# A change to a kernel

A Trainium2 kernel in Tile for eight cores. Each change is traced through the code before it is run; then its result is given, and at the end why.

## The inputs

From the reference program:

~~~python
D_MODEL = 1024
BATCH = 1
SEQ = 256
DEPTH = 2
CHUNK = 64
Q_BLOCK = 128
ATTN_HEADS = 4
ATTN_WIDTH = D_MODEL // 2
ATTN_HEAD_DIM = ATTN_WIDTH // (2 * ATTN_HEADS)
POOL_WINDOWS = (2, 4, 8, 16)
POOL_GROUPS = len(POOL_WINDOWS)
POOL_WIDTH = D_MODEL // 4
POOL_GROUP_DIM = POOL_WIDTH // POOL_GROUPS
LRU_WIDTH = D_MODEL // 4
LRU_BLOCKS = 4
LRU_BLOCK_DIM = LRU_WIDTH // LRU_BLOCKS
LRU_C = 8.0
CONV_WIDTH = 4
MIX_WIDTH = ATTN_WIDTH + POOL_WIDTH + LRU_WIDTH
IN_WIDTH = 3 * ATTN_WIDTH + POOL_WIDTH + 2 * LRU_WIDTH
IN_SPLITS = (ATTN_WIDTH, 2 * ATTN_WIDTH, 3 * ATTN_WIDTH,
             3 * ATTN_WIDTH + POOL_WIDTH, 3 * ATTN_WIDTH + POOL_WIDTH + LRU_WIDTH)
D_FF = ((8 * D_MODEL // 3 + 127) // 128) * 128
N_EXPERTS = 8
TOP_K = 2
MOE_BLOCK = 256
LN_EPS = 1e-5
HEAD_NORM_EPS = 1e-5
kernel_name = 'hybrid_diffattn_pool_rglru_moe_deepnorm'
~~~

## The kernel

This version passes the check below. Parts that the changes do not touch are left out, as marked.

~~~python
import math
import concourse.tile as tile
import concourse.bass as bass
from concourse import mybir
A8 = ("core_a", "core_b", "hbm")
BF = mybir.dt.bfloat16
F32 = mybir.dt.float32
I32 = mybir.dt.int32
ACT = mybir.ActivationFunctionType
ALU = mybir.AluOpType
AX = mybir.AxisListType
GROUPS = [list(range(8))]
ALPHA = 4.0 ** 0.25
LN_EPS = 1e-5
NEG = -1.0e30
def input_shard_spec():
    return {
# ... lines 18 to 20 left out
        "ffn_w_down": (None, A8, None),
# ... lines 22 to 25 left out
def kernel(tc, ins, outs):
    nc = tc.nc
    v, s, g, pe = nc.vector, nc.scalar, nc.gpsimd, nc.tensor
    pid = nc.partition_id()
    ab = pid // 5 + pid // 6 + pid // 7
    a_ = pid // 4
    grp = pid % 4
    def bcast(ap, n, axis=1):
        return ap
    import contextlib
    es = contextlib.ExitStack()
    with es:
        cst = es.enter_context(tc.sbuf_pool(name="cst", bufs=1))
# ... lines 39 to 45 stand in the diff
        s.preload_act_table_set("natural_log_exp_and_others")
        x_tok = act.tile([128, 2, 1024], BF, name="x_tok", tag="tok")
        for i in range(2):
            s.dma_start(out=x_tok[:, i, :], in_=ins["x"][0, 128 * i:128 * i + 128, :])
# ... lines 50 to 100 stand in the diff
        msrc = {n: ins[n][0, 0].rearrange("(k p) f -> p k f", p=128) for n in ("moe_w_gate", "moe_w_up", "moe_w_down")}
        dsrc = msrc["moe_w_down"]
        bulk = []
        for c in range(11):
            sl = slice(256 * c, 256 * c + 256)
            bulk.append((mg[:, :, sl], msrc["moe_w_gate"][:, :, sl]))
            bulk.append((mu[:, :, sl], msrc["moe_w_up"][:, :, sl]))
# ... lines 108 to 123 stand in the diff
        ident = cst.tile([128, 128], BF, name="ident")
        v.tensor_copy(out=ident[:], in_=identf[:])
        onesf = cst.tile([128, 128], F32, name="onesf")
        v.memset(onesf[:], 1.0)
        ones = cst.tile([128, 128], BF, name="ones")
        v.memset(ones[:], 1.0)
        triu = cst.tile([128, 128], BF, name="triu")
        v.memset(triu[:], 1.0)
        g.affine_select(out=triu[:], in_=triu[:], pattern=[[1, 128]], base=0, channel_multiplier=-1, compare_op=ALU.is_gt, fill=0.0)
        iota_c = cst.tile([128, 128], F32, name="iota_c")
        g.iota(iota_c[:], pattern=[[1, 128]], base=0, channel_multiplier=0, allow_small_or_imprecise_dtypes=True)
        qz = cst.tile([128, 2, 256], BF, name="qz")
        v.memset(qz[:], 0.0)
        mrow = cst.tile([128, 128], BF, name="mrow")
        v.memset(mrow[:], 0.0)
        v.memset(mrow[0:1, 0:64], 1.0)
        nrow = cst.tile([128, 128], BF, name="nrow")
# ... lines 141 to 145 left out
        win = cst.tile([128, 1], F32, name="win")
        v.tensor_copy(out=win[:], in_=wtab[:, bass.ds(grp, 1)])
        dmat = tmp.tile([128, 2, 256], F32, name="dmat", tag="ex", bufs=2)
        g.iota(dmat[:], pattern=[[-128, 2], [1, 256]], base=0, channel_multiplier=-1, allow_small_or_imprecise_dtypes=True)
        tcnt = tmp.tile([128, 256], F32, name="tcnt", tag="f256", bufs=8)
# ... lines 151 to 153 left out
        qmat = cst.tile([128, 2, 256], BF, name="qmat")
        for i in range(2):
            b1 = tmp.tile([128, 256], F32, name="b1", tag="f256", bufs=8)
            v.tensor_scalar(out=b1[:], in0=dmat[:, i, :], scalar1=win[:], scalar2=None, op0=ALU.is_lt)
            v.scalar_tensor_tensor(out=b1[:], in0=dmat[:, i, :], scalar=0.0, in1=b1[:], op0=ALU.is_ge, op1=ALU.mult)
            v.tensor_tensor(out=b1[:], in0=b1[:], in1=tcnt[:], op=ALU.mult)
            v.scalar_tensor_tensor(out=qmat[:, i, :], in0=dmat[:, i, :], scalar=0.0, in1=b1[:], op0=ALU.is_equal, op1=ALU.subtract)
        epsc = cst.tile([128, 1], F32, name="epsc")
        v.memset(epsc[:], 1e-5)
        onec = cst.tile([128, 1], F32, name="onec")
# ... lines 164 to 173 stand in the diff
        drv = cst.tile([128, 16], F32, name="drv")
        lamc = par[0:64, LAM:LAM + 2]
        e_ = cst.tile([64, 8], F32, name="e_")
        v.tensor_scalar(out=e_[:, 0:2], in0=lamc, scalar1=-1.0, scalar2=None, op0=ALU.mult)
        v.tensor_tensor(out=e_[:, 2:4], in0=e_[:, 0:2], in1=lamc, op=ALU.min)
        s.activation(out=e_[:, 2:4], in_=e_[:, 2:4], func=ACT.Exp)
        u_ = cst.tile([64, 8], F32, name="u_")
        v.tensor_scalar(out=u_[:, 0:2], in0=e_[:, 2:4], scalar1=1.0, scalar2=None, op0=ALU.add)
        v.tensor_scalar(out=u_[:, 2:4], in0=u_[:, 0:2], scalar1=-1.0, scalar2=None, op0=ALU.add)
        v.tensor_scalar(out=u_[:, 4:6], in0=u_[:, 2:4], scalar1=0.0, scalar2=None, op0=ALU.is_equal)
        s.activation(out=u_[:, 6:8], in_=u_[:, 0:2], func=ACT.Ln)
        v.tensor_tensor(out=u_[:, 6:8], in0=u_[:, 6:8], in1=u_[:, 4:6], op=ALU.add)
        v.tensor_tensor(out=u_[:, 2:4], in0=u_[:, 2:4], in1=u_[:, 4:6], op=ALU.add)
        v.reciprocal(out=u_[:, 2:4], in_=u_[:, 2:4])
        v.tensor_tensor(out=u_[:, 6:8], in0=u_[:, 6:8], in1=u_[:, 2:4], op=ALU.mult)
        v.tensor_tensor(out=u_[:, 6:8], in0=u_[:, 6:8], in1=e_[:, 2:4], op=ALU.mult)
        v.tensor_scalar(out=e_[:, 0:2], in0=e_[:, 0:2], scalar1=0.0, scalar2=None, op0=ALU.max)
# ... lines 191 to 197 stand in the diff
            v.tensor_scalar(out=drv[:, 10 + l:11 + l], in0=P(SUB + l), scalar1=1.0 - linit[l], scalar2=None, op0=ALU.mult)
        lsum = cst.tile([128, 2, 2], F32, name="lsum")
        lpr = tmp.tile([128, 2, 2, 64], F32, name="lpr", tag="f256", bufs=8)
        lv = lam_in[:].rearrange("p l (a b) d -> p l a b d", b=2)
        for l in range(2):
            v.tensor_tensor(out=lpr[:, l], in0=lv[:, l, :, 0, :], in1=lv[:, l, :, 1, :], op=ALU.mult)
        v.tensor_reduce(out=lsum[:], in_=lpr[:], axis=AX.X, op=ALU.add)
# ... lines 205 to 219 stand in the diff
            M = w.shape[2]
            p = bank()
            for k in range(8):
                pe.matmul(p[0:2, 0:M], gcol[:, n, k, :], w[:, k, :], start=(k == 0), stop=(k == 7))
# ... lines 224 to 241 stand in the diff
                inc = cc.remote_dma_broadcast_einops(out, in_, remote_sem=r, repeat="R p f -> S p R f")
                cc.wait_inc(r, inc, acquire=[out])
        def alltoall(out, in_, name):
            with tc.collective(replica_groups=GROUPS, shared_outs=[out], sems=1, stream=name) as cc:
                (r,) = cc.sems
                inc = cc.remote_dma_broadcast_einops(out, in_, remote_sem=r, rearrange="R P S F -> S P R F")
                cc.wait_inc(r, inc, acquire=[out])
        def norm_stats(z, name, residual=None):
            sp = bank()
            zsq = tmp.tile([128, 256], BF, name="zsq", tag="sq", bufs=2)
            s.activation(out=zsq[:], in_=z, func=ACT.Square)
            for i in range(2):
                pe.matmul(sp[:, i:i + 1], z[:, 128 * i:128 * i + 128], ones[:, 0:1], start=True, stop=True)
                pe.matmul(sp[:, 2 + i:3 + i], zsq[:, 128 * i:128 * i + 128], ones[:, 0:1], start=True, stop=True)
            s4 = tmp.tile([128, 4], F32, name="s4l")
# ... lines 257 to 262 stand in the diff
            v.tensor_reduce(out=st[:, 0:4], in_=sall[:].rearrange("p r c -> p c r"), axis=AX.X, op=ALU.add)
            v.tensor_scalar(out=st[:, 4:8], in0=st[:, 0:4], scalar1=1.0 / 1024, scalar2=None, op0=ALU.mult)
            v.tensor_tensor(out=st[:, 8:10], in0=st[:, 4:6], in1=st[:, 4:6], op=ALU.mult)
            v.scalar_tensor_tensor(out=st[:, 10:12], in0=st[:, 6:8], scalar=LN_EPS, in1=st[:, 8:10], op0=ALU.add, op1=ALU.subtract)
            s.activation(out=st[:, 12:14], in_=st[:, 10:12], func=ACT.Ln)
            s.activation(out=st[:, 6:8], in_=st[:, 12:14], func=ACT.Exp, scale=-0.5)
            return st
        def stat_rows(st, name, mean_too=True):
            cb = tmp.tile([128, 2, 2], BF, name="cb")
            v.tensor_copy(out=cb[:, :, 0], in_=st[:, 4:6])
            s.activation(out=cb[:, :, 1], in_=st[:, 12:14], func=ACT.Exp, scale=0.5)
            rp = bank(BF)
            for i in range(2):
                pe.transpose(rp[0:2, 128 * i:128 * i + 128], cb[:, i, :], ident[:])
            v.tensor_copy(out=srow[0:2, :], in_=rp[0:2, 0:256])
            if not mean_too:
                return None
            bp = bank()
            mb = act.tile([128, 512], F32, name=f"mb_{name}", tag="mb", bufs=1)
            for j in (2, 3, 0, 1):
                dg = tmp.tile([128, 128], F32, name="dg", bufs=2)
                v.tensor_scalar(out=dg[:], in0=identf[:], scalar1=st[:, 4 + j:5 + j], scalar2=None, op0=ALU.mult)
                pe.matmul(bp[:, 128 * j:128 * j + 128], onesf[:], dg[:], start=True, stop=True)
                if j == 3:
                    s.copy(out=mb[:, 256:512], in_=bp[:, 256:512])
            s.copy(out=mb[:, 0:256], in_=bp[:, 0:256])
            return mb
        def residual(z, mb, n, name):
            r = act.tile([128, 256], F32, name=f"res_{name}", tag="res", bufs=1)
            g.tensor_tensor(out=r[:], in0=z[:], in1=mb[:, 0:256], op=ALU.subtract)
            g.tensor_tensor(out=r[:], in0=r[:], in1=mb[:, 256:512], op=ALU.mult)
            g.tensor_scalar(out=r[:], in0=r[:], scalar1=aown[:, 2 * n:2 * n + 1], scalar2=aown[:, 2 * n + 1:2 * n + 2], op0=ALU.mult, op1=ALU.add)
            return r
        def exchange_z(z, name):
# ... lines 297 to 314 stand in the diff
                n = c1 - c0
                for i in range(2):
                    for k in range(8):
# ... lines 318 to 326 stand in the diff
                    v.tensor_copy(out=kT[:], in_=kp[:, 0:256])
                else:
                    v.tensor_tensor(out=kT[:], in0=kp[:, 0:256], in1=rb, op=ALU.mult)
                    rq = tmp.tile([128, 4], F32, name="rq")
                    v.tensor_scalar(out=rq[:, 0:2], in0=st[:, 6:8], scalar1=0.125, scalar2=None, op0=ALU.mult)
                    v.tensor_scalar(out=rq[:, 2:4], in0=st[:, 6:8], scalar1=-0.125, scalar2=None, op0=ALU.mult)
                s.copy(out=qz[0:64, 0, :], in_=qp[0:64, 0:256])
                v.tensor_copy(out=qz[64:128, 1, :], in_=qp[64:128, 0:256])
                order = (1, 0)
                sps, mxs, exs, pTs = {}, {}, {}, {}
                for b in order:
                    ke = 128 * (b + 1)
                    sp = bank()
# ... lines 340 to 343 left out
                proj_tok(vp, 2, 0, 128)
# ... lines 345 to 362 left out
                for b in order:
# ... lines 364 to 368 left out
                    tp = bank()
# ... lines 370 to 378 left out
                op_ = bank()
                rm = tmp.tile([128, 8], F32, name="rm", tag="mx")
                on = tmp.tile([128, 256], BF, name="on", tag="pd", bufs=2)
                sq = tmp.tile([128, 256], BF, name="sq", tag="sq", bufs=2)
                for b in order:
# ... lines 384 to 386 left out
                for b in order:
                    ob = op_[:, 128 * b:128 * b + 128]
                    s.activation(out=sq[:, 128 * b:128 * b + 128], in_=ob, func=ACT.Square, accum_out=rm[:, b:b + 1])
                v.tensor_copy(out=on[:], in_=op_[:, 0:256])
                s.activation(out=rm[:, 2:4], in_=rm[:, 0:2], func=ACT.Ln, scale=1.0 / 128, bias=epsc[:])
                s.activation(out=rm[:, 4:6], in_=rm[:, 2:4], func=ACT.Exp, scale=-0.5)
                tp = bank()
                for b in range(2):
                    dg2 = tmp.tile([128, 128], BF, name="dg2", bufs=2)
                    v.tensor_scalar(out=dg2[:], in0=ident[:], scalar1=rm[:, 4 + b:5 + b], scalar2=None, op0=ALU.mult)
# ... lines 397 to 455 stand in the diff
                s.activation(out=x2[:], in_=x2[:], func=ACT.Exp, scale=-1.0)
                g.tensor_tensor(out=x2[:], in0=x2[:], in1=xg[:], op=ALU.mult)
                v.tensor_tensor(out=yT[0:64, :], in0=hh[:], in1=x2[:], op=ALU.mult)
                ut = act.tile([128, 2, 64], BF, name="mix_ut")
                for i in range(2):
                    if stats is None:
                        s.copy(out=ut[:, i, :], in_=up[:, 64 * i:64 * i + 64])
                    else:
                        s.activation(out=ut[:, i, :], in_=up[:, 64 * i:64 * i + 64], func=ACT.Copy, scale=st[:, 6 + i:7 + i])
                pp = bank()
                for i in range(2):
                    pe.matmul(pp[0:64, 0:256], ut[:, i, :], qmat[:, i, :], start=(i == 0), stop=(i == 1))
                pT = act.tile([64, 256], BF, name="mix_ppT")
                s.copy(out=pT[:], in_=pp[0:64, 0:256])
                p2 = bank()
                pe.matmul(p2[64:128, 0:256], lruw[:, l, 2, :], pT[:], start=True, stop=True)
                s.activation(out=yT[64:128, :], in_=p2[64:128, 0:256], func=ACT.Copy, scale=drv[64:128, 8 + l:9 + l])
            return yT
# ... lines 474 to 489 stand in the diff
        zall = exchange_z(z, "a0")
        sall = norm_stats(z[:], "a0")
        FM = (128, 128, 96)
        gps = [bank() for _ in range(3)]
        firsts = []
        for f in range(3):
# ... lines 496 to 502 stand in the diff
        for f in range(3):
            M = FM[f]
            pe.matmul(gps[f][0:M, 0:256], csr[:, 128 * f:128 * f + M], srow[:], start=False, stop=True)
        srs = []
        for f in range(3):
            M = FM[f]
            gs = tmp.tile([128, 260], F32, name="gs", tag="f256", bufs=8)[0:M, 0:256]
            v.tensor_tensor(out=gs, in0=gps[f][0:M, 0:256], in1=rb[0:M, :], op=ALU.mult)
            t = tmp.tile([128, 260], F32, name="t", tag="f256", bufs=8)[0:M, 0:256]
            v.tensor_scalar(out=t, in0=gs, scalar1=-44.0, scalar2=None, op0=ALU.max)
            s.activation(out=t, in_=t, func=ACT.Exp, scale=-1.0)
            s.activation(out=t, in_=t, func=ACT.Ln, scale=1.0, bias=onec[0:M, :])
            s.activation(out=t, in_=t, func=ACT.Exp, scale=-1.0)
            g.tensor_tensor(out=gs, in0=gs, in1=rb[0:M, :], op=ALU.mult)
            v.tensor_tensor(out=t, in0=t, in1=gs, op=ALU.mult)
            srs.append(t)
        hid = act.tile([128, 3, 256], BF, name="hid")
        for f in range(3):
            M = FM[f]
            ups = bank()
            for k in range(8):
                pe.matmul(ups[0:M, 0:256], fu[:, k, 128 * f:128 * f + M], zall[:, k, :], start=(k == 0), stop=False)
            pe.matmul(ups[0:M, 0:256], csr[:, 352 + 128 * f:352 + 128 * f + M], srow[:], start=False, stop=True)
            v.tensor_tensor(out=hid[0:M, f, :], in0=srs[f], in1=ups[0:M, 0:256], op=ALU.mult)
        res = residual(z, mb, 0, "a0")
        fs = act.tile([128, 8, 256], BF, name="fs", tag="fs", bufs=1)
        for c in range(4):
            dp = bank()
            for cc in range(2):
                j = 2 * c + cc
                for f in range(3):
                    M = FM[f]
                    pe.matmul(dp[:, 256 * cc:256 * cc + 256], fd[0:M, f, 128 * j:128 * j + 128], hid[0:M, f, :], start=(f == 0), stop=(f == 2))
            o = fs[:, 2 * c:2 * c + 2, :].rearrange("p a t -> p (a t)")
            if c % 2 == 0:
                v.tensor_copy(out=o, in_=dp[:])
            else:
                s.copy(out=o, in_=dp[:])
# ... lines 541 to 546 stand in the diff
        z = act.tile([128, 256], BF, name="z_b0", tag="z", bufs=2)
# ... lines 548 to 557 stand in the diff
        zall = exchange_z(z, "a1")
        sall = norm_stats(z[:], "a1")
        lps = [bank(), bank()]
        for i in range(2):
            for k in range(8):
                m = pe.matmul(lps[i][:, 0:8], zall[:, k, 128 * i:128 * i + 128], wr_t[:, k, :], start=(k == 0), stop=False)
        stream(99, m)
        tps = []
        for i in range(2):
            tp = bank(BF)
            tps.append(tp)
            for k in range(8):
                pe.transpose(tp[:, 128 * k:128 * k + 128], zall[:, k, 128 * i:128 * i + 128], ident[:])
        st = stat_cols(sall, "a1")
        stat_rows(st, "a1", mean_too=False)
        for i in range(2):
            pe.matmul(lps[i][:, 0:8], srow[:, 128 * i:128 * i + 128], csr[:, 1088:1096], start=False, stop=True)
# ... lines 575 to 599 left out
        xg = act.tile([128, 8, 128], BF, name="xg", tag="th")
        for h in range(2):
            gp = bank()
# ... lines 603 to 606 left out
            for kk in range(4):
                k = 4 * h + kk
                gi, bi = P(L1G + 8 + k), P(L1B + 8 + k)
# ... lines 610 to 613 left out
        gt = act.tile([128, 2, 8], F32, name="gt")
# ... lines 615 to 617 left out
        for i in range(2):
# ... lines 619 to 621 left out
            s.activation(out=gt[:, i, :], in_=lg[:, i, :], func=ACT.Exp, bias=sc[:, i, 0:1])
            s.activation(out=sc[:, i, 1:2], in_=m8[:, i, 1:2], func=ACT.Exp, bias=sc[:, i, 0:1])
            v.tensor_scalar(out=sc[:, i, 2:3], in0=sc[:, i, 1:2], scalar1=1.0, scalar2=None, op0=ALU.add)
            v.reciprocal(out=sc[:, i, 3:4], in_=sc[:, i, 2:3])
            v.scalar_tensor_tensor(out=gt[:, i, :], in0=gt[:, i, :], scalar=sc[:, i, 3:4], in1=mkf[:, i, :], op0=ALU.mult, op1=ALU.mult)
        pp = bank()
        pe.matmul(pp[:, 0:8], triu[:], mk[:, 0, :], start=True, stop=True)
        pe.matmul(pp[:, 8:16], ones[:], mk[:, 0, :], start=True, stop=False)
        pe.matmul(pp[:, 8:16], triu[:], mk[:, 1, :], start=False, stop=True)
        pos = act.tile([128, 2, 8], F32, name="pos")
        v.tensor_copy(out=pos[:], in_=pp[:, 0:16].rearrange("p (i e) -> p i e", i=2))
        xres = act.tile([128, 2, 128], F32, name="xres")
        for i in range(2):
            g.tensor_tensor(out=xres[:, i, :], in0=ht[:, i, bass.ds(pid * 128, 128)], in1=gb[:, 0, :], op=ALU.mult)
            g.tensor_tensor(out=xres[:, i, :], in0=xres[:, i, :], in1=gb[:, 1, :], op=ALU.add)
            g.tensor_scalar(out=xres[:, i, :], in0=xres[:, i, :], scalar1=ALPHA, scalar2=None, op0=ALU.mult)
        mds = {}
        c = 10
        for (pool, n, tag) in ((act, 2, "hT"), (wp, 1, "w_out0"), (wp, 2, "fu"), (wp, 3, "fd"), (wp, 3, "w_in"), (wp, 1, "w_out1")):
            o = pool.tile([128, n, 1024], BF, name=f"md{c}", tag=tag, bufs=1)
            nc.sync.dma_start(out=o[:], in_=dsrc[:, c:c + n, :])
            for j in range(n):
                mds[c + j] = o[:, j, :]
            c += n
# ... lines 646 to 651 stand in the diff
            for (dst, w) in ((gps, mg), (ups, mu)):
                for ff in range(n):
                    f = f0 + ff
# ... lines 655 to 660 stand in the diff
            s.activation(out=t[:, 0:nn], in_=t[:, 0:nn], func=ACT.Ln, scale=1.0, bias=onec[:])
# ... lines 662 to 675 stand in the diff
                pe.matmul(y[:], hm[:, f, :], mdt(f)[:, 512 * j:512 * j + 512], start=(f == 0), stop=(f == 21))
        ys = act.tile([128, 8, 128], BF, name="ys", tag="mb")
        v.tensor_copy(out=ys[:, 0:4, :].rearrange("p a b -> p (a b)"), in_=y0[:])
        s.copy(out=ys[:, 4:8, :].rearrange("p a b -> p (a b)"), in_=y1[:])
        yr = act.tile([128, 8, 128], BF, name="yr")
        alltoall(yr[:], ys[:], "m1")
        zt = bank()
        for i in range(2):
            for e in range(8):
                pe.matmul(zt[:, 128 * i:128 * i + 128], ge[:, e, 128 * i:128 * i + 128], yr[:, e, :], start=(e == 0), stop=(e == 7))
        z2 = act.tile([128, 2, 128], F32, name="z2")
        st = act.tile([128, 4], F32, name="stf")
        jk = tmp.tile([128, 260], F32, name="jk", tag="f256", bufs=8)[:, 0:128]
        for i in range(2):
            v.scalar_tensor_tensor(out=z2[:, i, :], in0=xres[:, i, :], scalar=1.0, in1=zt[:, 128 * i:128 * i + 128], op0=ALU.mult, op1=ALU.add, accum_out=st[:, i:i + 1])
            s.activation(out=jk[:], in_=z2[:, i, :], func=ACT.Square, accum_out=st[:, 2 + i:3 + i])
# ... lines 692 to 702 left out
~~~

## The check

Each version is built for the chip and then run in the instruction-level simulator with its race detector on. The run must end, and the outputs must be finite and agree with the reference within bounds. A version can fail by a data race, a semaphore race, a deadlock, NaN or inf, wrong values, a read of memory that it has not written, or a refusal by the build. The simulator fills memory that was never written with NaN and refuses most reads of bytes that still belong to an earlier tile. Tile gives a tile its slot at its first write; tiles of one tag take their slots in the order in which the code first writes them, while other ready work may be reordered; a deadlock over slots is found when the kernel is built.

## Change 1, to the kernel above

~~~diff
--- before.py
+++ after.py
@@ -39,7 +39,9 @@
         wp = es.enter_context(tc.sbuf_pool(name="wts", bufs=1))
         act = es.enter_context(tc.sbuf_pool(name="act", bufs=1))
         tmp = es.enter_context(tc.sbuf_pool(name="tmp", bufs=3))
-        ps = es.enter_context(tc.psum_pool(name="ps", bufs=8))
+        ps = es.enter_context(tc.psum_pool(name="ps", bufs=7))
+        pw = es.enter_context(tc.psum_pool(name="pw", bufs=1))
+        wbank = pw.tile([128, 512], F32, name="wbank")
         def bank(dt=F32, shape=None):
             t = ps.tile([128, 512] if dt == F32 else [128, 1024], dt, name="bank", tag="bank")
             return t
@@ -50,51 +52,61 @@
         w_in_t = []
         bases = (1792, 1536, 1984)
         heads = (512, 0, 1024)
+        pid_s = nc.sync.partition_id()
+        a_s = nc.snap(pid_s // 4, engines=[mybir.EngineType.SP], min_val=0, max_val=1)
+        c_s = nc.snap((2 - a_s) * pid_s * 64, engines=[mybir.EngineType.SP], min_val=0, max_val=448)
+        def after(d, *insts):
+            for i_ in insts:
+                tc.add_manual_dep(d.ins, i_.ins.name, mybir.DependencyInfo(mybir.DependencyClass.Sync, mybir.DependencyReason.DATA), reason="order of the loads")
+            return d
         def load_w_in(l):
             w_in_t.append(wp.tile([128, 8, 3, 128], BF, name=f"w_in{l}", tag="w_in", bufs=1))
             src = ins["w_in"][l].rearrange("(k p) c -> p k c", p=128)
             for j in range(3):
-                off = 128 * grp + heads[j] * (1 - a_) + a_ * bases[j] - 64 * ab
-                off = nc.snap(off, min_val=0, max_val=2304 - 128) if hasattr(nc, "snap") else off
-                nc.sync.dma_start(out=w_in_t[l][:, :, j, :], in_=src[:, :, bass.ds(off, 128)])
-        load_w_in(0)
+                off = c_s + a_s * (bases[j] - heads[j] - 256) + heads[j]
+                off = nc.snap(off, engines=[mybir.EngineType.SP], min_val=0, max_val=2304 - 128)
+                d = nc.sync.dma_start(out=w_in_t[l][:, :, j, :], in_=src[:, :, bass.ds(off, 128)])
+            return d
+        w_first = load_w_in(0)
         w_out_t = []
-        def load_w_out(l):
+        def load_w_out(l, *first):
             w = wp.tile([128, 8, 128], BF, name=f"w_out{l}", tag=f"w_out{l}", bufs=1)
             src = ins["w_out"][l]
-            nc.sync.dma_start(out=w[:, 0:4, :], in_=src[0:512, :].rearrange("(r p) d -> p r d", p=128))
-            nc.sync.dma_start(out=w[0:64, 4:8, :], in_=src[768:1024, :].rearrange("(r p) d -> p r d", p=64))
-            nc.sync.dma_start(out=w[64:128, 4:8, :], in_=src[512:768, :].rearrange("(r p) d -> p r d", p=64))
+            after(nc.sync.dma_start(out=w[:, 0:4, :], in_=src[0:512, :].rearrange("(r p) d -> p r d", p=128)), *first)
+            after(nc.sync.dma_start(out=w[0:64, 4:8, :], in_=src[768:1024, :].rearrange("(r p) d -> p r d", p=64)), *first)
+            after(nc.sync.dma_start(out=w[64:128, 4:8, :], in_=src[512:768, :].rearrange("(r p) d -> p r d", p=64)), *first)
             w_out_t.append(w)
         prow = cst.tile([128, 128], BF, name="prow")
         v.memset(prow[:], 0.0)
+        prow2 = cst.tile([64, 128], BF, name="prow2")
         goff = grp * 64
         lruw = cst.tile([64, 2, 3, 64], BF, name="lruw")
+        s.dma_start(out=prow[0:8, 0:64], in_=ins["conv_w"].rearrange("l j c -> (l j) c")[:, bass.ds(goff, 64)])
         for i, n in enumerate(("lru_wa", "lru_wi", "pool_w")):
             s.dma_start(out=lruw[:, :, i, :], in_=ins[n][:, bass.ds(grp, 1)].rearrange("l o c d -> c (l o) d"))
-        s.dma_start(out=prow[64:72, 0:64], in_=ins["conv_w"].rearrange("l j c -> (l j) c")[:, bass.ds(goff, 64)])
         for i, n in enumerate(("conv_b", "lru_ba", "lru_bi", "lru_lambda")):
-            s.dma_start(out=prow[72 + 2 * i:74 + 2 * i, 0:64], in_=ins[n][:, bass.ds(goff, 64)])
-        s.dma_start(out=prow[80:82, 64:128], in_=ins["pool_scale"][:, bass.ds(goff, 64)])
-        s.dma_start(out=prow[82:84, :], in_=ins["attn_subln_g"][:, :])
-        for i, n in enumerate(("ln1_g", "ln1_b", "ln2_g", "ln2_b")):
-            s.dma_start(out=prow[16 * i:16 * i + 16, :], in_=ins[n].rearrange("l (k c) -> (l k) c", c=128))
+            c = 64 if n == "lru_bi" else 0
+            s.dma_start(out=prow[8 + 2 * i:10 + 2 * i, c:c + 64], in_=ins[n][:, bass.ds(goff, 64)])
+        s.dma_start(out=prow[16:18, 64:128], in_=ins["pool_scale"][:, bass.ds(goff, 64)])
+        s.dma_start(out=prow[18:20, :], in_=ins["attn_subln_g"][:, :])
         lam_in = cst.tile([128, 2, 4, 64], BF, name="lam_in")
         s.dma_start(out=lam_in[:], in_=ins["attn_lambda"].rearrange("l a d -> (l a d)").partition_broadcast(128).rearrange("p (l a d) -> p l a d", l=2, a=4))
-        wr_t = cst.tile([128, 8, 8], BF, name="wr_t")
-        nc.sync.dma_start(out=wr_t[:], in_=ins["router_w"][0].rearrange("(k p) e -> p k e", p=128))
-        load_w_out(0)
+        for i, n in enumerate(("ln1_g", "ln1_b", "ln2_g", "ln2_b")):
+            after(nc.sync.dma_start(out=prow2[16 * i:16 * i + 16, :], in_=ins[n].rearrange("l (k c) -> (l k) c", c=128)), w_first)
+        load_w_out(0, w_first)
         fg = wp.tile([128, 8, 352], BF, name="fg", tag="fg")
         fu = wp.tile([128, 8, 352], BF, name="fu", tag="fu")
         fd = wp.tile([128, 3, 1024], BF, name="fd", tag="fd")
-        nc.sync.dma_start(out=fg[:], in_=ins["ffn_w_gate"][0].rearrange("(k p) f -> p k f", p=128))
-        nc.sync.dma_start(out=fu[:], in_=ins["ffn_w_up"][0].rearrange("(k p) f -> p k f", p=128))
-        nc.sync.dma_start(out=fd[:, 0:2, :], in_=ins["ffn_w_down"][0][0:256].rearrange("(k p) f -> p k f", p=128))
-        nc.sync.dma_start(out=fd[0:96, 2, :], in_=ins["ffn_w_down"][0][256:352])
-        load_w_out(1)
+        after(nc.sync.dma_start(out=fg[:], in_=ins["ffn_w_gate"][0].rearrange("(k p) f -> p k f", p=128)), w_first)
+        after(nc.sync.dma_start(out=fu[:], in_=ins["ffn_w_up"][0].rearrange("(k p) f -> p k f", p=128)), w_first)
+        after(nc.sync.dma_start(out=fd[:, 0:2, :], in_=ins["ffn_w_down"][0][0:256].rearrange("(k p) f -> p k f", p=128)), w_first)
+        fd_ld = after(nc.sync.dma_start(out=fd[0:96, 2, :], in_=ins["ffn_w_down"][0][256:352]), w_first)
         gb = cst.tile([128, 4, 128], BF, name="gb")
-        for j, n in enumerate(("ln1_g", "ln1_b", "ln2_g", "ln2_b")):
-            nc.sync.dma_start(out=gb[:, j, :], in_=ins[n][1, bass.ds(pid * 128, 128)].partition_broadcast(128))
+        wr_t = cst.tile([128, 8, 8], BF, name="wr_t")
+        def load_late(first):
+            for j, n in enumerate(("ln1_g", "ln1_b", "ln2_g", "ln2_b")):
+                after(nc.sync.dma_start(out=gb[:, j, :], in_=ins[n][1, bass.ds(pid * 128, 128)].partition_broadcast(128)), first)
+            after(nc.sync.dma_start(out=wr_t[:], in_=ins["router_w"][0].rearrange("(k p) e -> p k e", p=128)), first)
         mg = wp.tile([128, 8, 2816], BF, name="mg")
         mu = wp.tile([128, 8, 2816], BF, name="mu")
         md = wp.tile([128, 10, 1024], BF, name="md")
@@ -108,16 +120,14 @@
         for c in range(5):
             bulk.append((md[:, 2 * c:2 * c + 2, :], dsrc[:, 2 * c:2 * c + 2, :]))
         bulk_i = [0]
-        def stream(n, after=None):
+        def stream(n, first):
             for _ in range(n):
                 if bulk_i[0] >= len(bulk):
                     return
                 o, i_ = bulk[bulk_i[0]]
                 bulk_i[0] += 1
-                d = nc.sync.dma_start(out=o, in_=i_)
-                if after is not None:
-                    tc.add_manual_dep(d.ins, after.ins.name, mybir.DependencyInfo(mybir.DependencyClass.Sync, mybir.DependencyReason.DATA), reason="keep the DMA queues free for the exchange")
-        stream(7)
+                after(nc.sync.dma_start(out=o, in_=i_), first)
+        stream(2, fd_ld)
         identf = cst.tile([128, 128], F32, name="identf")
         v.memset(identf[:], 1.0)
         g.affine_select(out=identf[:], in_=identf[:], pattern=[[-1, 128]], base=0, channel_multiplier=1, compare_op=ALU.is_equal, fill=0.0)
@@ -164,10 +174,30 @@
         v.memset(onec[:], 1.0)
         tinyc = cst.tile([128, 1], F32, name="tinyc")
         v.memset(tinyc[:], 1.0e-36)
+        zpad = cst.tile([64, 260], BF, name="zpad")
+        v.memset(zpad[:, 0:3], 0.0)
+        def warm(n):
+            for _ in range(n):
+                pe.matmul(wbank[:, 0:256], ones[:], onesf[:].bitcast(BF), start=True, stop=True)
+        hT = act.tile([128, 8, 256], BF, name="xT", tag="hT", bufs=1)
+        for h in range(2):
+            tp = bank(BF)
+            tpv = tp[:].rearrange("p (k t) -> p k t", k=4)
+            for kk in range(4):
+                k = 4 * h + kk
+                for i in range(2):
+                    pe.transpose(tpv[:, kk, 128 * i:128 * i + 128], x_tok[:, i, 128 * k:128 * k + 128], ident[:])
+            if h == 0:
+                v.tensor_copy(out=hT[:, 0:4, :], in_=tpv)
+            else:
+                s.copy(out=hT[:, 4:8, :], in_=tpv)
+        kp0 = bank()
+        for k in range(8):
+            pe.matmul(kp0[:, 0:256], w_in_t[0][:, k, 0, :], hT[:, k, :], start=(k == 0), stop=(k == 7))
         pps = bank(BF)
         pe.transpose(pps[:, 0:128], prow[:], ident[:])
-        par = cst.tile([128, 128], F32, name="par")
-        v.tensor_copy(out=par[:], in_=pps[:, 0:128])
+        par = cst.tile([128, 96], F32, name="par")
+        v.tensor_copy(out=par[:, 64:84], in_=pps[:, 0:20])
         def P(i, p0=0, p1=128):
             return par[p0:p1, i:i + 1]
         L1G, L1B, L2G, L2B, CW, CB, BA, BI, LAM, PSC, SUB = 0, 16, 32, 48, 64, 72, 74, 76, 78, 80, 82
@@ -191,7 +221,7 @@
         v.tensor_tensor(out=e_[:, 0:2], in0=e_[:, 0:2], in1=u_[:, 6:8], op=ALU.add)
         v.tensor_scalar(out=drv[0:64, 0:2], in0=e_[:, 0:2], scalar1=-16.0, scalar2=None, op0=ALU.mult)
         v.tensor_scalar(out=drv[0:64, 2:4], in0=e_[:, 0:2], scalar1=-8.0, scalar2=None, op0=ALU.mult)
-        v.tensor_scalar(out=drv[0:64, 4:8], in0=par[0:64, BA:BA + 4], scalar1=-1.0, scalar2=None, op0=ALU.mult)
+        v.tensor_scalar(out=drv[0:64, 4:6], in0=e_[:, 0:2], scalar1=16.0 * math.sqrt(0.5), scalar2=None, op0=ALU.mult)
         v.tensor_scalar(out=drv[64:128, 8:10], in0=par[64:128, PSC:PSC + 2], scalar1=-1.0, scalar2=None, op0=ALU.mult)
         linit = [0.8 - 0.6 * math.exp(-0.3 * l) for l in range(2)]
         for l in range(2):
@@ -205,15 +235,31 @@
         s.activation(out=lsum[:], in_=lsum[:], func=ACT.Exp)
         for l in range(2):
             v.scalar_tensor_tensor(out=drv[:, 12 + l:13 + l], in0=lsum[:, l, 1:2], scalar=linit[l], in1=lsum[:, l, 0:1], op0=ALU.subtract, op1=ALU.subtract)
+        lrug = cst.tile([64, 2, 4, 128], BF, name="lrug")
+        for l in range(2):
+            for j in range(4):
+                g.tensor_scalar(out=lrug[:, l, j, :], in0=lruw[:, l, 0:2, :].rearrange("c a d -> c (a d)"), scalar1=P(CW + 4 * l + j, 0, 64), scalar2=None, op0=ALU.mult)
+        cbb = cst.tile([64, 2], BF, name="cbb")
+        v.tensor_copy(out=cbb[:], in_=par[0:64, CB:CB + 2])
+        gbp = bank()
+        gbias = cst.tile([128, 2], F32, name="gbias")
+        for l in range(2):
+            pe.matmul(gbp[:, l:l + 1], lruw[:, l, 0:2, :].rearrange("c a d -> c (a d)"), cbb[:, l:l + 1], start=True, stop=True)
+        v.tensor_tensor(out=gbias[0:64, :], in0=gbp[0:64, 0:2], in1=par[0:64, BA:BA + 2], op=ALU.add)
+        v.tensor_tensor(out=gbias[64:128, :], in0=gbp[64:128, 0:2], in1=par[64:128, BI:BI + 2], op=ALU.add)
         gcol = cst.tile([128, 3, 8, 2], BF, name="gcol")
-        for n, (gi, bi) in enumerate(((L1G, L1B), (L2G, L2B), (L1G + 8, L1B + 8))):
-            v.tensor_scalar(out=gcol[:, n, :, 0], in0=par[:, gi:gi + 8], scalar1=-1.0, scalar2=None, op0=ALU.mult)
-            v.tensor_copy(out=gcol[:, n, :, 1], in_=par[:, bi:bi + 8])
         aown = cst.tile([128, 4], F32, name="aown")
-        for n, c in enumerate((L1G, L1B, L2G, L2B)):
-            v.tensor_scalar(out=aown[:, n:n + 1], in0=par[:, bass.ds(pid + c, 1)], scalar1=ALPHA, scalar2=None, op0=ALU.mult)
+        def ln_params():
+            pps2 = bank(BF)
+            pe.transpose(pps2[:, 0:64], prow2[:], ident[0:64, 0:64])
+            v.tensor_copy(out=par[:, 0:64], in_=pps2[:, 0:64])
+            for n, (gi, bi) in enumerate(((L1G, L1B), (L2G, L2B), (L1G + 8, L1B + 8))):
+                v.tensor_scalar(out=gcol[:, n, :, 0], in0=par[:, gi:gi + 8], scalar1=-1.0, scalar2=None, op0=ALU.mult)
+                v.tensor_copy(out=gcol[:, n, :, 1], in_=par[:, bi:bi + 8])
+            for n, c in enumerate((L1G, L1B, L2G, L2B)):
+                v.tensor_scalar(out=aown[:, n:n + 1], in0=par[:, bass.ds(pid + c, 1)], scalar1=ALPHA, scalar2=None, op0=ALU.mult)
         csr = cst.tile([128, 1096], BF, name="csr")
-        v.memset(csr[:], 0.0)
+        g.memset(csr[:], 0.0)
         srow = cst.tile([128, 256], BF, name="srow")
         v.memset(srow[:], 0.0)
         def fold(n, G0, w, c0, scale_eng):
@@ -224,18 +270,6 @@
             s.copy(out=csr[0:2, c0:c0 + M], in_=p[0:2, 0:M])
             for k in range(8):
                 scale_eng.tensor_scalar(out=w[:, k, :], in0=w[:, k, :], scalar1=P(G0 + k), scalar2=None, op0=ALU.mult)
-        hT = act.tile([128, 8, 256], BF, name="xT", tag="hT", bufs=1)
-        for h in range(2):
-            tp = bank(BF)
-            tpv = tp[:].rearrange("p (k t) -> p k t", k=4)
-            for kk in range(4):
-                k = 4 * h + kk
-                for i in range(2):
-                    pe.transpose(tpv[:, kk, 128 * i:128 * i + 128], x_tok[:, i, 128 * k:128 * k + 128], ident[:])
-            if h == 0:
-                v.tensor_copy(out=hT[:, 0:4, :], in_=tpv)
-            else:
-                s.copy(out=hT[:, 4:8, :], in_=tpv)
         def allgather(out, in_, name):
             with tc.collective(replica_groups=GROUPS, shared_outs=[out], sems=1, stream=name) as cc:
                 (r,) = cc.sems
@@ -257,6 +291,7 @@
             v.tensor_copy(out=s4[:], in_=sp[:, 0:4])
             sall = act.tile([128, 8, 4], F32, name=f"sall_{name}")
             allgather(sall[:], s4[:], f"s{name}")
+            warm(14)
             return sall
         def stat_cols(sall, name):
             st = act.tile([128, 16], F32, name=f"st_{name}")
@@ -297,18 +332,16 @@
             zall = act.tile([128, 8, 256], BF, name=f"zall_{name}", tag="zall", bufs=2)
             allgather(zall[:], z[:], name)
             return zall
-        def mixing(l, hT, stats=None):
+        def mixing(l, hT, kp, stats=None):
             w = w_in_t[l]
             yT = act.tile([128, 256], BF, name="mix_yT")
             C0 = 704
-            first = []
             if stats is not None:
                 st, mb = stats
                 rb = mb[:, 256:512]
             def proj_T(dst, j, c0, c1):
                 for k in range(8):
                     m = pe.matmul(dst[0:c1 - c0, 0:256], w[:, k, j, c0:c1], hT[:, k, :], start=(k == 0), stop=(k == 7 and stats is None))
-                    first.append(m)
                 if stats is not None:
                     pe.matmul(dst[0:c1 - c0, 0:256], csr[:, C0 + 128 * j + c0:C0 + 128 * j + c1], srow[:], start=False, stop=True)
             def proj_tok(dst, j, c0, c1):
@@ -318,9 +351,10 @@
                         pe.matmul(dst[:, n * i:n * i + n], hT[:, k, 128 * i:128 * i + 128], w[:, k, j, c0:c1], start=(k == 0), stop=(k == 7 and stats is None))
                     if stats is not None:
                         pe.matmul(dst[:, n * i:n * i + n], srow[:, 128 * i:128 * i + 128], csr[:, C0 + 128 * j + c0:C0 + 128 * j + c1], start=False, stop=True)
+            if stats is not None:
+                pe.matmul(kp[:, 0:256], csr[:, C0:C0 + 128], srow[:], start=False, stop=True)
             with tc.If(pid < 4) as cmp:
-                qp, kp, vp = bank(), bank(), bank()
-                proj_T(kp, 0, 0, 128)
+                qp, vp = bank(), bank()
                 proj_T(qp, 1, 0, 128)
                 kT = act.tile([128, 256], BF, name="mix_kT")
                 if stats is None:
@@ -397,59 +431,56 @@
                     pe.matmul(tp[:, 128 * b:128 * b + 128], on[:, 128 * b:128 * b + 128], dg2[:], start=True, stop=True)
                 v.tensor_scalar(out=yT[:], in0=tp[:, 0:256], scalar1=drv[:, 10 + l:11 + l], scalar2=None, op0=ALU.mult)
             with cmp.Else():
-                xp, gp, up = bank(), bank(), bank()
+                gp, up = bank(), bank()
                 f64 = lambda nm: tmp.tile([64, 260], F32, name=nm, tag="f256", bufs=8)
-                proj_T(xp, 0, 0, 64)
-                xpad = f64("mix_xpad")
-                v.memset(xpad[:, 0:3], 0.0)
+                xpb = zpad
                 if stats is None:
-                    v.tensor_copy(out=xpad[:, 3:259], in_=xp[0:64, 0:256])
+                    v.tensor_copy(out=xpb[:, 3:259], in_=kp[0:64, 0:256])
                 else:
-                    v.tensor_tensor(out=xpad[:, 3:259], in0=xp[0:64, 0:256], in1=rb[0:64, :], op=ALU.mult)
-                xc = f64("mix_xc")[:, 0:256]
-                xcb = act.tile([64, 256], BF, name="mix_xcb")
-                cw = lambda j: P(CW + 4 * l + j, 0, 64)
-                v.tensor_scalar(out=xc[:], in0=xpad[:, 3:259], scalar1=cw(3), scalar2=P(CB + l, 0, 64), op0=ALU.mult, op1=ALU.add)
-                for j in (2, 1, 0):
-                    v.scalar_tensor_tensor(out=(xcb[:] if j == 0 else xc[:]), in0=xpad[:, j:j + 256], scalar=cw(j), in1=xc[:], op0=ALU.mult, op1=ALU.add)
+                    v.tensor_tensor(out=xpb[:, 3:259], in0=kp[0:64, 0:256], in1=rb[0:64, :], op=ALU.mult)
+                proj_tok(up, 1, 0, 64)
                 rp = bank()
-                for i in range(2):
-                    pe.matmul(rp[0:64, 256 * i:256 * i + 256], lruw[:, l, i, :], xcb[:], start=True, stop=True)
+                for j in range(4):
+                    pe.matmul(rp[:, 0:256], lrug[:, l, j, :], xpb[:, j:j + 256], start=(j == 0), stop=(j == 3))
                 proj_T(gp, 2, 64, 128)
-                proj_tok(up, 1, 0, 64)
-                th = act.tile([64, 2, 256], F32, name="mix_th", tag="th")
-                for i in range(2):
-                    v.tensor_scalar(out=th[:, i, :], in0=rp[0:64, 256 * i:256 * i + 256], scalar1=par[0:64, BA + 2 * i + l:BA + 2 * i + l + 1], scalar2=-44.0, op0=ALU.add, op1=ALU.max)
+                th = act.tile([128, 256], F32, name="mix_th", tag="th")
+                v.tensor_scalar(out=th[:], in0=rp[:, 0:256], scalar1=gbias[:, l:l + 1], scalar2=-44.0, op0=ALU.add, op1=ALU.max)
                 s.activation(out=th[:], in_=th[:], func=ACT.Exp, scale=-1.0)
-                s.activation(out=th[:], in_=th[:], func=ACT.Ln, scale=1.0, bias=onec[0:64, :])
+                s.activation(out=th[:], in_=th[:], func=ACT.Ln, scale=1.0, bias=onec[:])
                 rv = f64("mix_rv")[:, 0:256]
-                s.activation(out=rv[:], in_=th[:, 0, :], func=ACT.Exp, scale=-1.0)
+                s.activation(out=rv[:], in_=th[0:64, :], func=ACT.Exp, scale=-1.0)
                 a2 = f64("mix_a2")[:, 0:256]
                 s.activation(out=a2[:], in_=rv[:], func=ACT.Exp, scale=drv[0:64, l:l + 1])
+                hy = f64("mix_hy")[:, 0:256]
+                s.activation(out=hy[:], in_=rv[:], func=ACT.Square, scale=drv[0:64, 4 + l:5 + l])
+                iv = f64("mix_iv")[:, 0:256]
+                s.activation(out=iv[:], in_=th[64:128, :], func=ACT.Exp, scale=-1.0)
+                xc = f64("mix_xc")[:, 0:256]
+                cw = lambda j: P(CW + 4 * l + j, 0, 64)
+                v.tensor_scalar(out=xc[:], in0=xpb[:, 3:259], scalar1=cw(3), scalar2=P(CB + l, 0, 64), op0=ALU.mult, op1=ALU.add)
+                for j in (2, 1, 0):
+                    v.scalar_tensor_tensor(out=xc[:], in0=xpb[:, j:j + 256], scalar=cw(j), in1=xc[:], op0=ALU.mult, op1=ALU.add)
                 av = f64("mix_av")[:, 0:256]
                 yv = f64("mix_yv")[:, 0:256]
                 v.tensor_scalar(out=yv[:], in0=rv[:], scalar1=drv[0:64, l:l + 1], scalar2=None, op0=ALU.mult)
-                pv = f64("mix_pv")[:, 0:256]
-                v.tensor_scalar(out=pv[:], in0=yv[:], scalar1=0.5, scalar2=1.0, op0=ALU.mult, op1=ALU.add)
-                v.tensor_tensor(out=pv[:], in0=pv[:], in1=yv[:], op=ALU.mult)
-                v.scalar_tensor_tensor(out=a2[:], in0=a2[:], scalar=-1.0, in1=pv[:], op0=ALU.add, op1=ALU.min)
+                v.tensor_tensor(out=hy[:], in0=hy[:], in1=yv[:], op=ALU.add)
+                v.scalar_tensor_tensor(out=a2[:], in0=a2[:], scalar=-1.0, in1=hy[:], op0=ALU.add, op1=ALU.min)
                 v.tensor_tensor(out=a2[:], in0=a2[:], in1=yv[:], op=ALU.max)
                 s.activation(out=a2[:], in_=a2[:], func=ACT.Ln, scale=-1.0, bias=tinyc[0:64, :])
+                s.activation(out=a2[:], in_=a2[:], func=ACT.Exp, scale=0.5)
                 s.activation(out=av[:], in_=rv[:], func=ACT.Exp, scale=drv[0:64, 2 + l:3 + l])
-                v.scalar_tensor_tensor(out=a2[:], in0=a2[:], scalar=0.5, in1=th[:, 1, :], op0=ALU.mult, op1=ALU.subtract)
-                s.activation(out=a2[:], in_=a2[:], func=ACT.Exp)
-                v.tensor_tensor(out=a2[:], in0=a2[:], in1=xcb[:], op=ALU.mult)
-                hh = f64("mix_hh")[:, 0:256]
-                v.tensor_tensor_scan(out=hh[:], data0=av[:], data1=a2[:], initial=0.0, op0=ALU.mult, op1=ALU.add)
+                v.tensor_tensor(out=iv[:], in0=iv[:], in1=xc[:], op=ALU.mult)
                 xg = f64("mix_xg")[:, 0:256]
                 if stats is None:
-                    v.tensor_copy(out=xg[:], in_=gp[0:64, 0:256])
+                    s.copy(out=xg[:], in_=gp[0:64, 0:256])
                 else:
                     v.tensor_tensor(out=xg[:], in0=gp[0:64, 0:256], in1=rb[0:64, :], op=ALU.mult)
-                x2 = f64("mix_x2")[:, 0:256]
-                g.tensor_tensor(out=x2[:], in0=xg[:], in1=xg[:], op=ALU.mult)
-                g.tensor_scalar(out=x2[:], in0=x2[:], scalar1=0.044715, scalar2=1.0, op0=ALU.mult, op1=ALU.add)
-                g.tensor_tensor(out=x2[:], in0=x2[:], in1=xg[:], op=ALU.mult)
+                v.tensor_tensor(out=a2[:], in0=a2[:], in1=iv[:], op=ALU.mult)
+                hh = yv
+                v.tensor_tensor_scan(out=hh[:], data0=av[:], data1=a2[:], initial=0.0, op0=ALU.mult, op1=ALU.add)
+                x2 = act.tile([64, 256], F32, name="mix_x2")
+                s.activation(out=x2[:], in_=xg[:], func=ACT.Square, scale=math.sqrt(0.044715))
+                g.scalar_tensor_tensor(out=x2[:], in0=x2[:], scalar=1.0, in1=xg[:], op0=ALU.add, op1=ALU.mult)
                 g.tensor_scalar(out=x2[:], in0=x2[:], scalar1=-27.0, scalar2=None, op0=ALU.max)
                 s.activation(out=x2[:], in_=x2[:], func=ACT.Exp, scale=-2.0 * math.sqrt(2.0 / math.pi))
                 s.activation(out=x2[:], in_=x2[:], func=ACT.Ln, scale=1.0, bias=onec[0:64, :])
@@ -474,16 +505,19 @@
         def out_proj(l, yT, res, name):
             yall = act.tile([128, 8, 256], BF, name=f"yall{l}", tag="yall", bufs=1)
             allgather(yall[:], yT[:], f"y{l}")
+            warm(14)
             zp = bank()
             for r in range(8):
-                m = pe.matmul(zp[:, 0:256], w_out_t[l][:, r, :], yall[:, r, :], start=(r == 0), stop=(r == 7))
+                pe.matmul(zp[:, 0:256], w_out_t[l][:, r, :], yall[:, r, :], start=(r == 0), stop=(r == 7))
             z = act.tile([128, 256], BF, name=f"z_{name}", tag="z", bufs=2)
             v.tensor_tensor(out=z[:], in0=res, in1=zp[:, 0:256], op=ALU.add)
             return z
         xres0 = act.tile([128, 256], F32, name="xres0", tag="res", bufs=1)
         g.tensor_scalar(out=xres0[:], in0=hT[:, bass.ds(pid, 1), :].rearrange("p o t -> p (o t)"), scalar1=ALPHA, scalar2=None, op0=ALU.mult)
-        yT = mixing(0, hT)
+        yT = mixing(0, hT, kp0)
+        ln_params()
         load_w_in(1)
+        load_w_out(1)
         fold(0, L1G, fg[:], 0, v)
         fold(0, L1G, fu[:], 352, g)
         z = out_proj(0, yT, xres0[:], "a0")
@@ -496,7 +530,7 @@
             M = FM[f]
             for k in range(8):
                 firsts.append(pe.matmul(gps[f][0:M, 0:256], fg[:, k, 128 * f:128 * f + M], zall[:, k, :], start=(k == 0), stop=False))
-        stream(5, firsts[0])
+        stream(6, firsts[0])
         st = stat_cols(sall, "a0")
         mb = stat_rows(st, "a0")
         rb = mb[:, 256:512]
@@ -541,6 +575,7 @@
         fold(1, L2G, w_in_t[1][:].rearrange("p k j c -> p k (j c)"), 704, g)
         fr = act.tile([128, 8, 256], BF, name="fr", tag="yall", bufs=1)
         alltoall(fr[:], fs[:], "f0")
+        warm(14)
         zp = bank()
         for r in range(8):
             pe.matmul(zp[:, 0:256], ident[:], fr[:, r, :], start=(r == 0), stop=(r == 7))
@@ -548,10 +583,14 @@
         v.tensor_tensor(out=z[:], in0=res[:], in1=zp[:, 0:256], op=ALU.add)
         zall = exchange_z(z, "b0")
         sall = norm_stats(z[:], "b0")
+        kp = bank()
+        for k in range(8):
+            m = pe.matmul(kp[:, 0:256], w_in_t[1][:, k, 0, :], zall[:, k, :], start=(k == 0), stop=False)
+        load_late(m)
+        stream(6, m)
         st = stat_cols(sall, "b0")
         mb = stat_rows(st, "b0")
-        stream(5, None)
-        yT = mixing(1, zall, (st, mb))
+        yT = mixing(1, zall, kp, (st, mb))
         fold(2, L1G + 8, wr_t[:], 1088, g)
         res = residual(z, mb, 1, "b0")
         z = out_proj(1, yT, res[:], "a1")
@@ -646,6 +685,14 @@
         def mdt(f):
             return md[:, f, :] if f < 10 else mds[f]
         hm = wp.tile([128, 22, 128], BF, name="hm", tag="fg")
+        ge = act.tile([128, 8, 256], BF, name="ge", tag="fs", bufs=1)
+        def combine(e):
+            tp = bank(BF)
+            for i in range(2):
+                sg = tmp.tile([128, 128], BF, name="sg", bufs=2)
+                v.tensor_scalar(out=sg[:], in0=iota_c[:], scalar1=pos[:, i, e:e + 1], scalar2=gt[:, i, e:e + 1], op0=ALU.is_equal, op1=ALU.mult)
+                pe.transpose(tp[:, 128 * i:128 * i + 128], sg[:], ident[:])
+            s.copy(out=ge[:, e, :], in_=tp[:, 0:256])
         for f0 in range(0, 22, 4):
             n = min(4, 22 - f0)
             gps, ups = bank(), bank()
@@ -655,6 +702,9 @@
                     for k in range(8):
                         pe.matmul(dst[:, 128 * ff:128 * ff + 128], w[:, k, 128 * f:128 * f + 128], xg[:, k, :], start=(k == 0), stop=(k == 7))
             nn = 128 * n
+            if 4 <= f0 < 20:
+                combine(f0 // 2 - 2)
+                combine(f0 // 2 - 1)
             t = tmp.tile([128, 512], F32, name="tm", tag="ex", bufs=2)
             v.tensor_scalar(out=t[:, 0:nn], in0=gps[:, 0:nn], scalar1=-44.0, scalar2=None, op0=ALU.max)
             s.activation(out=t[:, 0:nn], in_=t[:, 0:nn], func=ACT.Exp, scale=-1.0)
@@ -662,14 +712,6 @@
             s.activation(out=t[:, 0:nn], in_=t[:, 0:nn], func=ACT.Exp, scale=-1.0)
             v.tensor_tensor(out=t[:, 0:nn], in0=t[:, 0:nn], in1=gps[:, 0:nn], op=ALU.mult)
             v.tensor_tensor(out=hm[:, f0:f0 + n, :].rearrange("p f c -> p (f c)"), in0=t[:, 0:nn], in1=ups[:, 0:nn], op=ALU.mult)
-        ge = act.tile([128, 8, 256], BF, name="ge", tag="fs", bufs=1)
-        for e in range(8):
-            tp = bank(BF)
-            for i in range(2):
-                sg = tmp.tile([128, 128], BF, name="sg", bufs=2)
-                v.tensor_scalar(out=sg[:], in0=iota_c[:], scalar1=pos[:, i, e:e + 1], scalar2=gt[:, i, e:e + 1], op0=ALU.is_equal, op1=ALU.mult)
-                pe.transpose(tp[:, 128 * i:128 * i + 128], sg[:], ident[:])
-            s.copy(out=ge[:, e, :], in_=tp[:, 0:256])
         y0, y1 = bank(), bank()
         for f in range(22):
             for (j, y) in ((0, y0), (1, y1)):
~~~

### Trace

1. The hunks in order.
   - Pools: `ps` goes from 8 to 7 slots; `pw` adds one slot for `wbank`.
   - Loads: `w_in` offsets come from `pid_s`, `a_s`, `c_s`; `after` adds manual dependencies; `prow` is repacked, and `prow2` takes the norm rows; `gb` and `wr_t` move into `load_late`.
   - `stream` always takes an instruction: counts 2, 6, 6, 99.
   - Setup: `zpad`, `warm`, an earlier `hT`, and `kp0`; `par` is 96 wide.
   - `drv[0:64, 4:6]`, `lrug`, `cbb`, `gbias` and `ln_params` are new; `csr` is zeroed by GpSimd.
   - `mixing` takes `kp`; the Else branch is rewritten around `lrug` and a 128-partition `th`.
   - `warm(14)` follows several collectives; `load_w_out(1)` moves after `mixing(0)`.
   - Layer 1 starts `kp` before its statistics; `combine` moves into the expert loop.

2. PSUM size. Seven `bank` slots of 2 KiB plus `wbank` at 128×512 F32, 2 KiB, make 8 banks, exactly what the Trainium skill's PSUM page gives per partition. `wbank` is written only by TensorE and never read. `onesf[:].bitcast(BF)` is 128×256 and both operands are fully memset. The warm matmuls each use `start=True` in a bank of their own, so no other group's bits are cleared.

3. Do seven slots starve? `kp0` is written before the branch and read in both branches, so assume it holds one slot through the whole If/Else. Six remain.
   - Attention: `qp`, `vp`, `sp`, `sp`, then `tp`, `tp`, `op_`, `tp`. `qp` is emptied by the two `qz` copies ahead of the scores, so the later tiles find slots as earlier ones are read.
   - Else: `gp`, `up`, `rp`, `pp`, `p2` are five, six with `kp`.
   - Layer-0 FFN: three `gps` plus a statistics bank, `rp` and `bp` make six; each later `ups` follows releases.
   - Router: `lps` ×2 and `tps` ×2 are held, with one `rp`. The consumer lines 575 to 599 are left out, but four held leave three.
   - Expert loop: `gps`, `ups`, two `tp` are four; the `tp` copies come before the ACT work on `t` and depend only on earlier Vector work.
   No cycle appears.

4. Offsets. Core 0: `c_s` = 0, offsets 512, 0, 1024. Core 3: `c_s` = 2·3·64 = 384, giving 896, 384, 1408, the old `128*grp + heads`. Core 4: `c_s` = 256, and j=0 gives 256 + (1792−512−256) + 512 = 1792, as before. Core 7: 448 + 704 + 1024 = 2176 for j=2, equal to the bound 2304−128. `c_s` reaches its stated maximum of 448 on core 7. The product of two register values and the `engines=` argument are builder matters that the lines do not refute.

5. Parameter packing. `prow` row r becomes `par` column 64+r through `par[:, 64:84]`. `conv_w` rows 0 to 7 give 64 to 71 (CW), then 72, 74, 76, 78, 80, 82 match CB, BA, BI, LAM, PSC, SUB. `lru_bi` sits in columns 64:128 of `prow`, therefore partitions 64:128, where `gbias[64:128, :]` reads it. The earlier `drv[0:64, 4:8]` reader of BA to BI is gone. `prow` is memset in full first. `prow2` rows 0 to 63 are covered by four 16-row loads; its transpose uses `ident[0:64, 0:64]` and yields 128×64.

6. Are columns 0:64 of `par` read before written? Only `gcol`, `aown` and `fold` read them. `ln_params()` stands after `mixing(0...)` and before the first `fold`; `residual` comes later still. `gb` is read at `xres` and `wr_t` by `fold(2...)`, both after `load_late(m)`. That suspicion is answered by code order plus Tile's tracking.

7. Load order. `after` passes `d.ins` and the earlier instruction's name, the same direction as the removed call. `w_first`, `fd_ld`, `firsts[0]` and `m` all exist before use and all come earlier in program order; none depends on the loads it gates. Bulk has 22 + 5 = 27 entries: 2, 8, 14, then 99 finishes them before the experts. `load_w_in(1)` waits for `w_in0`, whose last readers are in `mixing(0)`. `w_out_t` still receives entry 0 then entry 1 before `out_proj(1)`.

8. The shared `kp`. Old cores 0 to 3 used j=0, columns 0:128 for k; cores 4 to 7 used 0:64 for `xp`. The new full product holds both. Layer 0 uses `stop=(k == 7)`. Layer 1 leaves the group open after k=7 with `stop=False` and adds `csr[:, C0:C0 + 128]` inside `mixing`, before the If; `fold(1...)` has both scaled `w_in_t[1]` and filled that `csr` range at 704. Other groups in between use other slots, so the open group's bits survive.

9. Convolution into gates. `zpad[:, 0:3]` is zero, 3:259 is written from `kp`, and reads `j:j + 256` end at 259 for j=3. Column 259 is never read. Four matmuls have K=64, M=128, N=256 and accumulate `cw(j)` times the gate weights; the conv bias passes through `gbp`, whose two columns are separate single-matmul groups. Thus `rp[0:64]` is the recurrence gate and `rp[64:128]` the input gate. bf16 `xpb` and `lrug` add rounding of ordinary bf16 size.

10. Gate algebra. `drv[0:64, 4:6]` is 16·sqrt(0.5)·softplus, so Square of `rv` gives y²/2 and `hy + yv` equals the old (y/2+1)·y. `iv` is exp(−ln(1+e^−x)), the sigmoid; sqrt by `Exp` with scale 0.5, times `iv*xc`, equals the old product. Ln stays positive through `tinyc`. `hh = yv` overwrites `yv` only after the `max` read it.
   The GELU term: Square with scale sqrt(0.044715), then (x2+1)·xg, matches the three removed operations.

11. Legality. ACT reads `th[64:128]` and writes partitions 0 to 63, both aligned starts. Vector operations with two SBUF inputs here start both at partition 0; the `gbias[64:128]` add has one PSUM input and one SBUF input. GpSimd's `scalar_tensor_tensor` touches SBUF only; whether the engine carries it, the Trainium skill does not say. The `f256` tag sees eight tiles in Else (rv, a2, hy, iv, xc, av, yv, xg) for eight slots; `mix_x2` moved to `act`.

12. Space. Additions are about 2048 (`lrug`), 520 (`zpad`), 256 (`prow2`), 1024 (`mix_x2`) and small tiles, less 512 (`mix_xcb`) and 128 (`par`): some 3.3 KB. The total cannot be formed from the lines given.

13. `combine`: f0 = 4, 8, 12, 16 gives e = 0–1, 2–3, 4–5, 6–7, all eight. `ge` takes the `fs` slot, whose tile was last read by the `f0` all-to-all; `pos` and `gt` precede it.

14. Forecast. No fault was met. The riskiest new access is the open `kp` group, closed by its own slot and the `stop=True` matmul before the If. What remains is builder acceptance of the GpSimd operation, the register product and the space. A pass is expected.

Verdict before the run: it passes the check (chance of passing: 77 in 100).

### Result

The version was refused by the build.

~~~text
ValueError: I-510: Engine Pool is invalid for TensorScalarPtr instruction. Must be DVE. A scalar_tensor_tensor runs only on the Vector engine (DVE), and the compiler refuses the program. Use nc.vector.scalar_tensor_tensor
~~~

## Trying a fix

The message names a `TensorScalarPtr` instruction on engine Pool and says that a `scalar_tensor_tensor` runs only on the Vector engine. The change adds one such call on `g`, in the Else branch of `mixing`: `g.scalar_tensor_tensor(out=x2[:], in0=x2[:], scalar=1.0, in1=xg[:], op0=ALU.add, op1=ALU.mult)`. It folds two removed GpSimd operations, the add of 1.0 and the multiplication by `xg`, into one instruction that this engine does not carry. Step 11 left that question open. The repair has to compute `(x2 + 1) * xg` with legal instructions. Issuing the same instruction from `v` keeps the fusion; splitting it on `g` would undo it. Every other printed `scalar_tensor_tensor` is already on `v`; the remaining `g` operations on `x2` are plain `tensor_scalar` and `tensor_tensor`.

~~~diff
--- before.py
+++ after.py
@@ -481,5 +481,5 @@
                 x2 = act.tile([64, 256], F32, name="mix_x2")
                 s.activation(out=x2[:], in_=xg[:], func=ACT.Square, scale=math.sqrt(0.044715))
-                g.scalar_tensor_tensor(out=x2[:], in0=x2[:], scalar=1.0, in1=xg[:], op0=ALU.add, op1=ALU.mult)
+                v.scalar_tensor_tensor(out=x2[:], in0=x2[:], scalar=1.0, in1=xg[:], op0=ALU.add, op1=ALU.mult)
                 g.tensor_scalar(out=x2[:], in0=x2[:], scalar1=-27.0, scalar2=None, op0=ALU.max)
                 s.activation(out=x2[:], in_=x2[:], func=ACT.Exp, scale=-2.0 * math.sqrt(2.0 / math.pi))
~~~

The only printed `scalar_tensor_tensor` on `g` is gone, so this refusal should not return. `x2` and `xg` both start at partition 0 in SBUF, and the operation overwrites `x2` at the same addresses. Tile orders it after the ScalarE `Square` and before the GpSimd clamp. No tile or slot is added. The refusal may have hidden a second fault: the SBUF total cannot be recounted from printed lines, and the seven PSUM slots are tight. A pass is more likely than not. Chance of passing: 77 in 100.

The patched version was refused by the build.

~~~text
ValueError: Not enough space for pool "tmp" with 20.625 kb per partition, max_allocated=0 in MemoryType.SB. There was 17.625 kb per partition left
Pool allocated at kernel.py:41
~~~

### A second try, on top of the first

The first fault is gone: the build gets past the Pool instruction and shows a space fault that it hid. Pool `tmp` needs 20.625 kb per partition and 17.625 kb is left, so 3072 bytes are missing. `cst` and `act` are opened before it. The change adds `lrug` 2048, `zpad` 544 as padded, `prow2` 256, `cbb` and `gbias` 64, less 128 for `par`; in `act`, `mix_x2` adds 1024 and `mix_xcb` frees 512. The sum is 3296. A repair must free 3072 bytes. `lrug` and `mix_x2` live only in Else, after `x_tok` is last read, so both can reuse its `tok` slot, one layer of `lrug` at a time. That frees exactly 3072. Moving `lam_in`, dead after setup, to the later `fs` slot frees 1024 more.

~~~diff
--- before.py
+++ after.py
@@ -90,5 +90,5 @@
         s.dma_start(out=prow[16:18, 64:128], in_=ins["pool_scale"][:, bass.ds(goff, 64)])
         s.dma_start(out=prow[18:20, :], in_=ins["attn_subln_g"][:, :])
-        lam_in = cst.tile([128, 2, 4, 64], BF, name="lam_in")
+        lam_in = act.tile([128, 2, 4, 64], BF, name="lam_in", tag="fs", bufs=1)
         s.dma_start(out=lam_in[:], in_=ins["attn_lambda"].rearrange("l a d -> (l a d)").partition_broadcast(128).rearrange("p (l a d) -> p l a d", l=2, a=4))
         for i, n in enumerate(("ln1_g", "ln1_b", "ln2_g", "ln2_b")):
@@ -236,8 +236,4 @@
         for l in range(2):
             v.scalar_tensor_tensor(out=drv[:, 12 + l:13 + l], in0=lsum[:, l, 1:2], scalar=linit[l], in1=lsum[:, l, 0:1], op0=ALU.subtract, op1=ALU.subtract)
-        lrug = cst.tile([64, 2, 4, 128], BF, name="lrug")
-        for l in range(2):
-            for j in range(4):
-                g.tensor_scalar(out=lrug[:, l, j, :], in0=lruw[:, l, 0:2, :].rearrange("c a d -> c (a d)"), scalar1=P(CW + 4 * l + j, 0, 64), scalar2=None, op0=ALU.mult)
         cbb = cst.tile([64, 2], BF, name="cbb")
         v.tensor_copy(out=cbb[:], in_=par[0:64, CB:CB + 2])
@@ -435,4 +431,7 @@
                 f64 = lambda nm: tmp.tile([64, 260], F32, name=nm, tag="f256", bufs=8)
                 xpb = zpad
+                lrug = act.tile([64, 4, 128], BF, name=f"lrug{l}", tag="tok")
+                for j in range(4):
+                    g.tensor_scalar(out=lrug[:, j, :], in0=lruw[:, l, 0:2, :].rearrange("c a d -> c (a d)"), scalar1=P(CW + 4 * l + j, 0, 64), scalar2=None, op0=ALU.mult)
                 if stats is None:
                     v.tensor_copy(out=xpb[:, 3:259], in_=kp[0:64, 0:256])
@@ -442,5 +441,5 @@
                 rp = bank()
                 for j in range(4):
-                    pe.matmul(rp[:, 0:256], lrug[:, l, j, :], xpb[:, j:j + 256], start=(j == 0), stop=(j == 3))
+                    pe.matmul(rp[:, 0:256], lrug[:, j, :], xpb[:, j:j + 256], start=(j == 0), stop=(j == 3))
                 proj_T(gp, 2, 64, 128)
                 th = act.tile([128, 256], F32, name="mix_th", tag="th")
@@ -479,5 +478,5 @@
                 hh = yv
                 v.tensor_tensor_scan(out=hh[:], data0=av[:], data1=a2[:], initial=0.0, op0=ALU.mult, op1=ALU.add)
-                x2 = act.tile([64, 256], F32, name="mix_x2")
+                x2 = act.tile([64, 256], F32, name="mix_x2", tag="tok")
                 s.activation(out=x2[:], in_=xg[:], func=ACT.Square, scale=math.sqrt(0.044715))
                 v.scalar_tensor_tensor(out=x2[:], in0=x2[:], scalar=1.0, in1=xg[:], op0=ALU.add, op1=ALU.mult)
~~~

The moves free 4096 bytes against 3072 missing, so `tmp` should fit with 1024 to spare. The `tok` slot holds 4096 bytes; its printed order is `x_tok`, `lrug0`, `mix_x2`, `lrug1`, `mix_x2`, each written after the last use of the one before. `lam_in` is read well before `fs` is written. The risks are a left-out user of either tag, slot reuse inside one arm, and a PSUM or race fault not yet reached. Chance of passing: 76 in 100.

The patched version passed the check.

The first repair was built alone and removed the refusal of the Pool instruction. The moves of `lrug`, `mix_x2` and `lam_in` were tried only together, on top of it, and the patched version was not run on a chip. The patch cures both faults for the check and keeps the fused operation. "`lrug` and `mix_x2` live only in Else" is false for `lrug`: it was filled in setup and only read there. Filling both layers early is given up. That `tok` and `fs` are free rests partly on left-out lines.

## Why change 1 failed

The deciding rule is the build's own, printed in its message: the engine alone makes the instruction illegal, whatever its operands, shapes or memory. The removed GELU lines were protected because their three Pool instructions were a `tensor_tensor`, a `tensor_scalar` and another `tensor_tensor`.

The second fault has a rule of its own. Every tag of a pool keeps room for its largest tile, times its slots, for as long as the pool is open (here the whole kernel), whether or not its tiles are in use at the same time. All SBUF pools that are open together share one partition's space, and the pool that no longer fits is the one refused, even where the growth lies in pools opened before it. A tile placed under an existing tag that is at least as large takes no further room.

On a chip. The build refuses this version, so no program exists and nothing reaches a chip.

The trace in hindsight. Step 11 reached the first line and left open whether GpSimd carries the operation. It checked only that the operands lie in SBUF; step 14 named the open point again and still forecast a pass, at 77. The printed code gave a warning: all the printed kernel's `scalar_tensor_tensor` calls are on `v`, while `g` has only other operations, and the old GELU lines spent three Pool instructions where two would have done. That is a hint; the rule itself is the message's.

Step 12 came close to the second fault. Its named additions, 2048 + 520 + 256 + 1024 less 640, come to 3208 bytes, and `gbias` (8 bytes) and `cbb` (4) leave that near its 3.3 KB. The total could indeed not be formed from the printed lines, but this net growth was a real risk with no further saving named against it, and the build then found 3 kb too little. Step 14 named both open points, so the forecast weighed them too lightly.

Step 3 is wrong that the `tp` copies of the expert loop depend only on earlier Vector work. Each copy also waits for the TensorE transposes that fill its `tp`, and `gt` is written in part by ScalarE. All of these come earlier in the code, so no cycle follows.

Step 6 is wrong that only `gcol`, `aown` and `fold` read columns 0:64 of `par`: the router part also takes `gi, bi = P(L1G + 8 + k), P(L1B + 8 + k)`. Those lines stand after `ln_params()`, so its conclusion is not changed.

To carry over. When a change fuses several GpSimd operations into a `scalar_tensor_tensor`, check the issuing engine as well as the operands: the build accepts that instruction only on the Vector engine. When it also adds tiles and their total cannot be formed, count the growth as a risk and look for slots that are idle at that point.
